# A change to a kernel

A Trainium2 kernel in raw Bass. Each change is traced through the code before it is run; then its result is given, and at the end why.

## The inputs

From the reference program:

~~~python
D_MODEL = 1024
BATCH = 1
SEQ = 256
DEPTH = 2
PLE_DIM = 256
D_FF = 2816
EPS = 1e-6
ROPE_THETA = 10000.0
RET_THETA = 10000.0
N_NORMS = 7
A_HEADS = 4
A_DK = 128
A_DV = 128
A_CHUNK = 64
B_Q_HEADS = 8
B_KV_HEADS = 2
B_HEAD_DIM = 64
B_WINDOW = 128
B_BLOCK = 128
C_HEADS = 4
C_DK = 256
C_DV = 512
C_CHUNK = 128
N_EVEN = (DEPTH + 1) // 2
N_ODD = DEPTH // 2
A_KW = A_HEADS * A_DK
A_VW = A_HEADS * A_DV
B_QW = B_Q_HEADS * B_HEAD_DIM
B_KW = B_KV_HEADS * B_HEAD_DIM
EVEN_SPLITS = [A_KW, 2 * A_KW, 2 * A_KW + A_VW, 2 * A_KW + 2 * A_VW, 2 * A_KW + 2 * A_VW + B_QW,
               2 * A_KW + 2 * A_VW + B_QW + B_KW]
EVEN_IN = 2 * A_KW + 2 * A_VW + B_QW + 2 * B_KW
EVEN_OUT = A_VW + B_QW
C_KW = C_HEADS * C_DK
C_VW = C_HEADS * C_DV
ODD_SPLITS = [C_KW, 2 * C_KW, 2 * C_KW + C_VW]
ODD_IN = 2 * C_KW + 2 * C_VW
ODD_OUT = C_VW
GRID_W = 64
CTX_LEN = 256
N_MIXERS = 3
POOL_WINDOWS = (2, 4, 8, 16)
POOL_GROUPS = 4
POOL_GW = D_MODEL // POOL_GROUPS
HEAD_DIM = 128
def setup_inputs(seed=0):
    out = dict(first_inputs(seed))
    for name, value in second_inputs(seed + 1).items():
        if name != "x":
            out[name + "_2"] = value
    return out
def setup_inputs(seed=0):
    import zlib
    import numpy as np
    out = dict(_drawn_inputs(seed))
    spreads = {}
    factors = {'hgrn_lb': 5.278,
     'ctx_2': 8.0,
     'ada_b_2': 2.848,
     'norm_g_2': 8.0,
     'pool_scale_2': 8.0,
     'attn_q_g_2': 8.0,
     'attn_k_g_2': 8.0,
     'final_g_2': 2.838}
    for name, (base, spread) in spreads.items():
        noise = np.random.default_rng([zlib.crc32(name.encode()), seed]).standard_normal(out[name].shape)
        drawn = base * np.exp(spread * noise) if base else spread * noise
        out[name] = __import__('jax').numpy.asarray(drawn.astype(out[name].dtype))
    for name, factor in factors.items():
        out[name] = (out[name] * factor).astype(out[name].dtype)
    return out
~~~

## The kernel

This version passes the check below. Parts that the changes do not touch are left out, as marked.

~~~python
from contextlib import ExitStack
import numpy as np
import concourse.bass as bass
from concourse import mybir
F32 = mybir.dt.float32
F32R = mybir.dt.float32r
I32 = mybir.dt.int32
ACT = mybir.ActivationFunctionType
ALU = mybir.AluOpType
AX_X = mybir.AxisListType.X
P = 128
D = 1024
KT = D // P
SEQ = 256
MT = SEQ // P
SLAB = 2048
NSLOT = 3
EPS = 1e-6
D_FF = 2816
FFN_STEPS = D_FF // 256
MLP_H = 4096
MLP_STEPS = MLP_H // 512
# ... lines 23 to 26 left out
ADA_STEPS = 12
# ... lines 28 to 71 left out
    def take(self):
        self.next += 1
        return self.back(1)
# ... lines 75 to 80 left out
def build(nc, T, out):
    with ExitStack() as ctx:
        def sb(name, shape, dt=F32):
            return ctx.enter_context(nc.sbuf_tensor(name, shape, dt))
        sems = {}
        def S(name):
            if name not in sems:
                sems[name] = ctx.enter_context(nc.semaphore(name))
            return sems[name]
# ... lines 90 to 92 left out
        h_lat = sb("h_lat", [P, MT, D])
        h_ctx = sb("h_ctx", [P, MT, D])
        xt_hi = sb("xt_hi", [P, KT, SEQ], F32R)
        xt_lo = sb("xt_lo", [P, KT, SEQ], F32R)
        ht_hi = sb("ht_hi", [P, 4, SEQ], F32R)
        ht_lo = sb("ht_lo", [P, 4, SEQ], F32R)
# ... lines 99 to 102 left out
        tmp = sb("tmp", [P, 2048])
        gain = sb("gain", [P, D])
# ... lines 105 to 110 left out
        mod = sb("mod", [P, 2, 2, 2, KT])
        rope_cos = sb("rope_cos", [P, MT, 160])
        rope_sin = sb("rope_sin", [P, MT, 160])
        ssq = sb("ssq", [P, 4, MT])
        rstd = sb("rstd", [P, 4, MT])
# ... lines 116 to 122 stand in the diff
        ident = const[:, C_IDENT:C_TRI]
        def acc(m):
            return ps[:, 2 * m:2 * m + 2, :].rearrange("p b n -> p (b n)")
        def bank(b):
            return ps[:, b, :]
        def region(a, *shape):
            n = int(np.prod(shape))
            names = "abcde"[:len(shape)]
            spec = f"p ({' '.join(names)}) -> p {' '.join(names)}"
            return arena[:, a:a + n].rearrange(spec, **dict(zip(names, shape)))
        def cut(ap, *shape):
            names = "abcde"[:len(shape)]
            spec = f"p ({' '.join(names)}) -> p {' '.join(names)}"
            return ap.rearrange(spec, **dict(zip(names, shape)))
# ... lines 137 to 163 left out
        junk = arena[:, 14336:15360]
# ... lines 165 to 168 left out
        z_s = gate_s
# ... lines 170 to 209 left out
        xn_c = region(5632, MT, D)
        xn_l = region(10240, MT, D)
# ... lines 212 to 214 left out
        C = region(9280, 2, SEQ + 2 * PAD)
# ... lines 216 to 221 stand in the diff
        kT_a = region(2048, 2, 4, SEQ)
        qT_a = cut(tmp[:], 8, SEQ)
        rope_tab = (region(4096, 4, MT, 64), region(9728, 4, MT, 64))
        rope_t = region(5632, 2, 256)
        YCK = region(7680, MT, 512)
# ... lines 227 to 231 left out
        final_g = table[:]
# ... lines 233 to 245 left out
        def _(sp):
# ... lines 247 to 310 left out
                def step(i):
                    load(block4(w1, 0, (i + 1) * 512))
                    load(block4(w1, 1, (i + 1) * 512))
                    load(wide(w2, 4 * i))
                    load(wide(w2, 4 * i + 2))
# ... lines 316 to 334 left out
            for j in range(4):
# ... lines 336 to 344 stand in the diff
            n = {k: 0 for k in ("x", "x2", "epi", "pj", "xn", "mlp")}
            def three(dst, a_hi, a_lo, slot, c0, width, start, stop):
                hi, lo = w_hi[:, slot, c0:c0 + width], w_lo[:, slot, c0:c0 + width]
                pe.matmul(dst, a_hi, hi, start=start, stop=False)
                pe.matmul(dst, a_hi, lo, start=False, stop=False)
                return pe.matmul(dst, a_lo, hi, start=False, stop=stop)
            def slab(slot, uses, half):
                pe.wait_ge(S(f"lo{slot}"), 2 * uses - 1 + half)
# ... lines 353 to 411 left out
            def tile_rows(m, slot, a_hi, a_lo, k0, k, first=False, final=False, b0=None):
                for h in range(2):
                    last = three(bank((2 * m if b0 is None else b0) + h), a_hi[:, k0 + k, m * P:(m + 1) * P],
                                 a_lo[:, k0 + k, m * P:(m + 1) * P], slot, k * 1024 + h * 512, 512, first, final)
                if m:
                    last.then_inc(S(f"used{slot}"), 1)
                return last
            def last_rows(k0, a_hi=xt_hi, a_lo=xt_lo, fill=True):
                slots = (ring.take(), ring.take())
                for m in range(MT):
                    for k in range(4):
# ... lines 423 to 427 left out
                        last = tile_rows(m, slot, a_hi, a_lo, k0 + k // 2 * 2, k % 2, final=k == 3)
# ... lines 429 to 434 stand in the diff
            def hidden(tag, j, tiles):
                pe.wait_ge(S(tag + "h1"), 2 * j + 2)
                for b in range(tiles // 2):
                    for k in range(2):
                        for m in range(MT):
                            c = (2 * b + k) * P
                            last = turn(ps[:, 6 + b, k * SEQ + m * P:k * SEQ + (m + 1) * P], h1[:, m, c:c + P])
                    last.then_inc(S(tag + "ht_ps"), 1)
# ... lines 443 to 468 left out
            def gate_row(l, part, v, halves, b0):
                pe.wait_ge(S("mod_set"), l + 1)
                for half in halves:
                    for k in range(4):
                        g = ada_of(l, part, v)[:, 4 * half + k:4 * half + k + 1].to_broadcast([P, P])
                        last = pe.matmul(ps[:, b0 + half, k * P:(k + 1) * P], g, ident, start=True, stop=True)
                    last.then_inc(S("gate_ps"), 1)
# ... lines 476 to 499 left out
            def ctx_job_read(i):
                if i == 0:
                    pe.wait_ge(S("gate_set"), 2)
# ... lines 503 to 506 left out
            def xn_fill(m, src, b0=6):
                for b in range(2):
                    if n["x2"]:
                        pe.wait_ge(S("x2_t"), 2 * n["x2"] - 1 + b)
                    for k in range(4):
                        c = (4 * b + k) * P
# ... lines 513 to 527 stand in the diff
                                     slot, k % 4 * 512, 512, k == 0, k == KT - 1)
                        if m and k % 2:
                            last.then_inc(S(f"used{slot}"), 1)
                    if m == 0:
                        last.then_inc(S(sig0), 1)
            def ffn(run, out0=4):
                base = FFN_STEPS * run
                ada = ADA_STEPS * run
                if out0 == 0:
                    pe.wait_ge(S("acc_free"), 4 * n["epi"] - 2)
# ... lines 538 to 573 left out
                last.then_inc(S("acc0"), 1)
# ... lines 575 to 583 left out
            vec_rows = tmp[:, 0:384].rearrange("p (j n) -> p j n", j=3)
# ... lines 585 to 591 stand in the diff
            def even_chunk(c, width, jobs):
# ... lines 593 to 595 left out
                out0 = 4 + 2 * (c % 2)
                per = 2048 // width
                if width == 512:
                    slots = (ring.take(), ring.take())
                else:
                    slots = (ring.take(),)
# ... lines 602 to 900 left out
            pe.wait_ge(S("y_lo"), 8)
# ... lines 902 to 910 stand in the diff
                        for b in range(2):
# ... lines 912 to 922 left out
                            if k == KT - 1 and b == 0:
                                last.then_inc(S("m_up0"), 1)
                        last.then_inc(S(f"used{slot}"), 1)
# ... lines 926 to 934 stand in the diff
                    job(i)
                    pe.wait_ge(S("m_ht"), 2 * (base + i) + 1)
                    add_rows(ht_hi, ht_lo, 0, i == 0, False)
                    pe.wait_ge(S("m_ht"), 2 * (base + i) + 2)
# ... lines 939 to 946 stand in the diff
                add_rows(ht_hi, ht_lo, 0, False, False)
                job(MLP_STEPS)
                pe.wait_ge(S("m_ht"), 2 * (base + MLP_STEPS))
                add_rows(ht_hi, ht_lo, 2, False, True)
# ... lines 951 to 957 stand in the diff
                elif i < 3:
# ... lines 959 to 972 left out
            def lat_job_read(i):
                if i == 0:
                    pe.wait_ge(S("gate_set"), 4)
# ... lines 976 to 979 left out
                elif i == 5:
# ... lines 981 to 987 stand in the diff
                elif i == 1:
                    gate_row(1, 2, 0, (0, 1), 6)
# ... lines 990 to 994 left out
            def gate_job_read(i):
                if i < 2:
                    pe.wait_ge(S("gate_set"), 8 + 2 * i)
# ... lines 998 to 1045 left out
            pe.wait_ge(S("x2_lo"), 2 * n["x2"])
            up(4, "pj0")
            def lat_fill():
                wait_xn()
# ... lines 1050 to 1058 stand in the diff
            up(6, "pj0")
            pe.wait_ge(S("a_rope"), 1)
# ... lines 1061 to 1065 left out
            turn_heads(YQ[0], 0)
            chunk_free(5)
# ... lines 1068 to 1074 stand in the diff
            pe.wait_ge(S("a_rope"), 3)
# ... lines 1076 to 1111 left out
            out_rows(0, 3).then_inc(S("acc0"), 1)
            n["epi"] += 1
            out_rows(1, 2)
# ... lines 1115 to 1132 stand in the diff
            n = {k: 0 for k in ("x", "x2", "sq", "epi", "pj", "gate", "pool", "mlp")}
            def split_half(slot, uses, half):
# ... lines 1135 to 1138 left out
                act.activation(w_hi[:, slot, c], raw[:, slot, c], ACT.Copy).then_inc(S(f"hi{slot}"), 1)
            def split(halves=(0, 1)):
# ... lines 1141 to 1155 stand in the diff
                for i in range(i0, i1):
# ... lines 1157 to 1159 left out
                    else:
                        act.wait_ge(S("x_lo"), base + i - 1)
# ... lines 1162 to 1164 left out
            def x_high_as_is(m, b, b0=6):
                act.wait_ge(S("x_ps"), 4 * n["x"] + 2 * m + b + 1)
# ... lines 1167 to 1187 stand in the diff
                    x_high_as_is(1, b, 4)
            def gate_copy(dst, half, b):
                act.wait_ge(S("gate_ps"), n["gate"] + 1)
                n["gate"] += 1
                act.activation(dst[:, half * 512:(half + 1) * 512], bank(b), ACT.Copy).then_inc(S("gate_set"), 1)
            def xn_tile0(h, xn):
# ... lines 1194 to 1202 stand in the diff
                if n["pool"]:
# ... lines 1204 to 1212 left out
            def x2_turn(scale, bias, b0=6):
# ... lines 1214 to 1227 left out
            def acc_when_done(m):
                if m == 0:
                    act.wait_ge(S("acc0"), n["epi"] + 1)
                else:
                    wait_used(3)
                return acc(m)
            def gain_of(l, j):
                c = (l * N_NORMS + j) * KT
                return norm_t[:, c:c + KT]
# ... lines 1237 to 1239 left out
            def ffn(run, out0=4):
# ... lines 1241 to 1254 left out
                def turned(i):
                    act.wait_ge(S("f_ht_ps"), base + i + 1)
                    act.activation(ht_hi[:, 2 * (i % 2):2 * (i % 2) + 2, :], cut(bank(6), 2, SEQ),
                                   ACT.Copy).then_inc(S("f_ht_hi"), 1)
# ... lines 1259 to 1289 left out
                if run % 2:
                    act.wait_ge(S("pt_ps"), l + 1)
                    act.activation(pt_hi[:], cut(bank(5), 2, SEQ), ACT.Copy).then_inc(S("pt_hi"), 1)
                ada_row(run)
                if run == 3:
                    xn_tile0(h_ctx, xn_c)
# ... lines 1296 to 1302 stand in the diff
            act.dma_start(a[0:32, 2, :], T["norm_g_2"].rearrange("l n (k c) -> (l n k) c", c=P)).then_inc(S("vec_in"), 16)
# ... lines 1304 to 1333 left out
            def evict(c, m, func=ACT.Copy, scale=None):
                chunk_done(c, m)
                col, width = EVEN_CHUNKS[c]
                return act.activation(Ye[:, m, col:col + width], ps[:, 4 + 2 * (c % 2) + m, 0:width], func,
                                      scale=rstd[:, k, m:m + 1] if scale is None else scale)
# ... lines 1339 to 1392 left out
            def o_squares(m):
                act.wait_ge(S("e_o"), m + 3)
                for h in range(4):
                    i = 4 * m + h
                    last = act.activation(o_junk[:, i, :], ps[:, 4 + m, h * P:(h + 1) * P], ACT.Square,
                                          accum_out=ssq_h[:, i:i + 1])
# ... lines 1399 to 1413 left out
            def ple(l):
                for _ in range(4):
                    split()
                def gate_when_done(m):
                    src = acc_when_done(m)
# ... lines 1419 to 1425 stand in the diff
                split((1,))
                if l:
                    mods = (scale_of(0, 1, 1), ada_of(0, 3, 1))
# ... lines 1429 to 1498 left out
            def mlp(job, b0=4, last=False):
                base = MLP_STEPS * n["mlp"]
                n["mlp"] += 1
                def turned(j):
                    for half in range(2):
                        if j == base:
                            act.wait_ge(S("m_ht_ps"), 2 * j // MLP_STEPS + half + 1)
                        else:
                            act.wait_ge(S("m_h1"), 2 * j + half + 1)
                            wait_used(4 - half)
                        act.activation(ht_hi[:, 2 * half:2 * half + 2, :],
                                       cut(bank(6 + half) if j == base else h1[:, half, :], 2, SEQ),
                                       ACT.Copy).then_inc(S("m_ht_hi"), 1)
                def relu(j, k_back, b0=4):
                    for m in range(MT):
                        if m == 0:
                            act.wait_ge(S("m_up0"), j + 1)
                        else:
# ... lines 1517 to 1526 stand in the diff
                    relu(base + i + 1, 3)
                    job(i)
# ... lines 1529 to 1534 left out
                    split()
# ... lines 1536 to 1543 stand in the diff
                elif i < 3 and i > 0:
# ... lines 1545 to 1551 left out
                elif i == 7:
                    for _ in range(4):
                        x2_turn(scale_of(0, 1, 0), ada_of(0, 3, 0))
# ... lines 1555 to 1562 stand in the diff
                elif i == 1:
                    act.wait_ge(S("acc_free"), 4 * 9)
                    gate_copy(table, 0, 6)
                    gate_copy(table, 1, 7)
                elif i == 7:
# ... lines 1568 to 1574 stand in the diff
                for m in range(MT):
                    for h in range(4):
                        i = cols + 4 * m + h
                        last = act.activation(junk[:, (4 * m + h) * P:(4 * m + h) * P + P], y[:, m, h * P:(h + 1) * P], ACT.Square,
                                              accum_out=ssq_h[:, i:i + 1])
                last.then_inc(S("a_sq"), 1)
            def evict(c, to):
                act.wait_ge(S("pj0"), n["pj"] + c + 1)
                act.activation(to, bank(4 + 2 * (c % 2)), ACT.Copy).then_inc(S("pj_act"), 1)
# ... lines 1584 to 1594 left out
            def turned_weights(b):
                for j in (0, 2):
                    act.wait_ge(S("a_pT"), 4 * b + j + 1)
                    act.activation(PT_a[b % 2][:, j], cut(bank(4 * (b % 2) + j), 4, P),
                                   ACT.Copy).then_inc(S("a_PTa"), 1)
            mods = (scale_of(1, 0, 0), ada_of(1, 0, 0))
# ... lines 1601 to 1603 left out
            evict(0, YCK[:, 0])
            split()
# ... lines 1606 to 1617 stand in the diff
            head_squares(YK, 2, 24)
# ... lines 1619 to 1651 left out
            mods = (scale_of(1, 1, 0), ada_of(1, 3, 0))
# ... lines 1653 to 1672 stand in the diff
            n = {k: 0 for k in ("x", "x2", "sq", "epi", "pj", "ple", "step", "pool", "y", "mlp")}
            TT = dve.tensor_tensor
            def step(ins):
                n["step"] += 1
                ins.then_inc(S("dve_step"), 1)
                dve.wait_ge(S("dve_step"), n["step"])
# ... lines 1679 to 1683 left out
            def split(halves=(0, 1)):
                slot, uses = ring.back(1) if halves == (1,) else ring.take()
                for half in halves:
                    split_half(slot, uses, half)
# ... lines 1688 to 1709 left out
                tile_product(m, half, acc(m), "acc_free")
# ... lines 1711 to 1722 left out
                tile_update(0, "acc_free", done)
# ... lines 1724 to 1730 left out
                tile_update(1, "acc_free", done)
# ... lines 1732 to 1738 left out
                tile_update(0, "acc_free", done)
# ... lines 1740 to 1745 left out
                tile_update(1, "acc_free", done)
# ... lines 1747 to 1750 left out
            def gain_of(l, j):
                c = (l * N_NORMS + j) * KT
                return norm_t[:, c:c + KT]
# ... lines 1754 to 1812 left out
            def ffn(run, out0=4):
# ... lines 1814 to 1823 left out
                def ht_low(i):
                    dve.wait_ge(S("f_ht_hi"), base + i + 1)
                    half = slice(2 * (i % 2), 2 * (i % 2) + 2)
                    TT(ht_lo[:, half, :], cut(bank(6), 2, SEQ), ht_hi[:, half, :].bitcast(F32),
                       ALU.subtract).then_inc(S("f_ht"), 1)
                gated(base, out0)
                split()
                for i in range(FFN_STEPS - 1):
# ... lines 1832 to 1835 left out
                    if run == 0 and i == 5:
                        top = tmp[:, 0:512]
# ... lines 1838 to 1844 stand in the diff
                        step(TT(lb, lb_in[:, 0], top, ALU.mult))
                        step(dve.tensor_scalar(homlb, lb, -0.5, 0.5, ALU.mult, ALU.add))
# ... lines 1847 to 1865 left out
                if run % 2:
# ... lines 1867 to 1873 stand in the diff
            dve.wait_ge(S("silu_c"), 1)
# ... lines 1875 to 2170 left out
            def mlp(job, b0=4, last=False):
                base = MLP_STEPS * n["mlp"]
                n["mlp"] += 1
                def squared_relu(j, b0=4):
                    for m in range(MT):
                        dve.wait_ge(S("m_relu"), 2 * j + m + 1)
                        if j > base:
                            dve.wait_ge(S("m_ht"), 2 * j + m - 1)
                        TT(h1[:, m, :], bank(b0 + m), relu_s[:, m, :], ALU.mult).then_inc(S("m_h1"), 1)
                def ht_low(j):
                    for half in range(2):
                        dve.wait_ge(S("m_ht_hi"), 2 * j + half + 1)
                        TT(ht_lo[:, 2 * half:2 * half + 2, :],
# ... lines 2184 to 2193 stand in the diff
                    squared_relu(base + i + 1)
                    job(i)
# ... lines 2196 to 2198 left out
                if not last:
                    job(MLP_STEPS - 1)
# ... lines 2201 to 2207 stand in the diff
                        pool_sums(xn_l, g)
                elif i in (3, 4):
                    dve.wait_ge(S("gate_set"), 4)
# ... lines 2211 to 2219 left out
            mlp(lat_job, b0=0)
# ... lines 2221 to 2232 stand in the diff
                slot, uses = ring.back(k_back)
                dve.wait_ge(S(f"used{slot}"), 2 * uses)
                dve.tensor_copy(to, bank(5 + 2 * (c % 2))).then_inc(S("pj_dve"), 1)
            def key_norm(y, cols, count):
                dve.wait_ge(S("rstd_h"), count)
                yh = y.rearrange("p m (h d) -> p (m h) d", d=P)
                return TT(yh, yh, rstd_h[:, cols].unsqueeze(2).to_broadcast([P, 8, P]), ALU.mult)
            def rope_heads(y, tab, c):
# ... lines 2241 to 2244 left out
                for m in range(MT):
                    x = y[:, m].rearrange("p (h s x d) -> p h s x d", h=4, s=2, x=2)
                    x1, x2 = x[:, :, :, 0, :], x[:, :, :, 1, :]
# ... lines 2248 to 2280 left out
            split()
# ... lines 2282 to 2296 stand in the diff
            step(key_norm(YK, slice(24, 32), 7))
# ... lines 2298 to 2324 left out
            for b in range(2):
# ... lines 2326 to 2357 stand in the diff
            def step(ins):
                n["step"] += 1
                ins.then_inc(S("pool_step"), 1)
                pool.wait_ge(S("pool_step"), n["step"])
# ... lines 2362 to 2371 stand in the diff
                    tile_scale(m, factor)
            def head_scale(cols, width):
                step(pool.tensor_scalar(rstd_h[:, cols], ssq_h[:, cols], 1.0 / width, EPS, ALU.mult, ALU.add))
                pool.tensor_tensor(rstd_h[:, cols], rstd_h[:, cols], minus_half[:, cols],
                                   ALU.pow).then_inc(S("rstd_h"), 1)
            def load_gain(l, j):
                if n["epi"]:
                    pool.wait_ge(S("h_upd"), 4 * n["epi"])
                n["epi"] += 1
                pool.dma_start(gain[:], T["norm_g"][l, j].partition_broadcast(P)).then_inc(S("gain_in"), 16)
# ... lines 2382 to 2485 left out
            for i, cols in enumerate((0, 24, 8, 16)):
                pool.wait_ge(S("a_sq"), i + 1)
                head_scale(slice(cols, cols + 8), 128)
# ... lines 2489 to 2495 stand in the diff
          "pool_w_2", "pool_scale_2", "attn_w_qkv_2", "attn_w_o_2", "attn_q_g_2", "attn_k_g_2", "final_g_2")
# ... lines 2497 to 2509 left out
~~~

## The check

Each version is built for the chip and then run in the instruction-level simulator with its race detector on. The run must end, and the outputs must be finite and agree with the reference within bounds. A version can fail by a data race, a semaphore race, a deadlock, NaN or inf, wrong values, a read of memory that it has not written, or a refusal by the build. The simulator fills memory that was never written with NaN and refuses most reads of bytes that still belong to an earlier tile. The race detector takes semaphore waits and drains, with what follows from them, as order. Queue order serves between TensorE's matmuls and transposes, except in the row-tile case below; on another engine it does not order a compute instruction's write after an earlier compute instruction's read, whatever the distance. It also counts as data races, when nothing orders them, two engines on one PSUM bank and 32-partition quadrant, reads included; two matmuls from different row tiles of one tiling mode into one bank and quadrant; and two Pool instructions in which different Q7 cores both read or both write the same 16 partitions, the cores being counted from each operand's start partition. A wait on an engine's compute instruction covers its earlier compute instructions. Most reads of SBUF or PSUM bytes last written under another tensor's name are refused, padding included.

## Change 1, to the kernel above

~~~diff
--- before.py
+++ after.py
@@ -116,7 +116,6 @@
         ssq_h = sb("ssq_h", [P, 32])
         rstd_h = sb("rstd_h", [P, 32])
         minus_half = sb("minus_half", [P, 32])
-        zeros = sb("zeros", [P, 512], mybir.dt.bfloat16)
         pos_i = sb("pos_i", [P, MT], I32)
         small = sb("small", [P, 256])
         ps = ctx.enter_context(nc.psum_tensor("ps", [P, 8, 512], F32))
@@ -216,6 +215,7 @@
         t_x = region(12288, 2, 4, P)
         relu_s = region(13312, MT, 512)
         out_t = region(8192, MT, D)
+        f_t = region(5632, MT, D)
         VL = region(0, MT, 512)
         VC = region(1024, MT, 512)
         qk_g = cut(arena[:, 1024:1280], 2, P)
@@ -336,9 +336,11 @@
                 load(wide(T["attn_w_o_2"][0], 2 * j))
             mlp(1)
             for m in range(MT):
-                sp.wait_ge(S("out_ready"), m + 1)
-                sp.dma_start(out[0, m * P:(m + 1) * P], out_t[:, m]).then_inc(S("stored"), 16)
-            sp.wait_ge(S("stored"), 32)
+                for half, sig in ((0, "out_ready"), (1, "out_ready1")):
+                    c = slice(512 * half, 512 * half + 512)
+                    sp.wait_ge(S(sig), m + 1)
+                    sp.dma_start(out[0, m * P:(m + 1) * P, c], out_t[:, m, c]).then_inc(S("stored"), 16)
+            sp.wait_ge(S("stored"), 64)
         @block.tensor
         def _(pe):
             ring = Ring()
@@ -429,6 +431,20 @@
                     if m == 0:
                         last.then_inc(S("acc0"), 1)
                         n["epi"] += 1
+            def final_rows(split):
+                slots = (ring.take(), ring.take())
+                for k in range(4):
+                    pe.wait_ge(S("m_ht"), split - 1 + k // 2)
+                    slot, uses = slots[k // 2]
+                    slab(slot, uses, k % 2)
+                    last = tile_rows(0, slot, ht_hi, ht_lo, k // 2 * 2, k % 2, final=k == 3)
+                last.then_inc(S("acc0"), 1)
+                for h in range(2):
+                    for k in range(4):
+                        slot, uses = slots[k // 2]
+                        last = three(bank(2 + h), ht_hi[:, k, P:2 * P], ht_lo[:, k, P:2 * P], slot,
+                                     k % 2 * 1024 + h * 512, 512, False, k == 3)
+                    last.then_inc(S("acc0"), 1)
             def acc_is_free():
                 if n["epi"]:
                     pe.wait_ge(S("acc_free"), 4 * n["epi"])
@@ -513,15 +529,15 @@
                         last = turn(ps[:, b0 + b, k * P:(k + 1) * P], src[:, m, c:c + P])
                     last.then_inc(S("x2_ps"), 1)
                 n["x2"] += 1
-            def up_tiles(out0, sig0, f=None, at=(), do=None):
+            def up_tiles(out0, sig0, f=None, at={}):
                 slots = (ring.take(), ring.take())
                 for m in range(MT):
                     for k in range(KT):
                         slot, uses = slots[k // 4]
                         if m == 0 and k % 2 == 0:
                             slab(slot, uses, k // 2 % 2)
-                        if (m, k) == at:
-                            do()
+                        if (m, k) in at:
+                            at[m, k]()
                         if f is not None:
                             pe.wait_ge(S("x2_lo"), 2 * (f + m) + k // 4 + 1)
                         last = three(bank(out0 + m), xt_hi[:, k, m * P:(m + 1) * P], xt_lo[:, k, m * P:(m + 1) * P],
@@ -585,7 +601,6 @@
             for j, rows_j in enumerate((112, 96, 56)):
                 turn(ps[:, j, 0:rows_j], vec_rows[0:rows_j, j, :]).then_inc(S("vec_ps"), 1)
             pe.wait_ge(S("x_in0"), 16)
-            pe.wait_ge(S("zeros_set"), 1)
             pe.wait_ge(S("vec_set"), 3)
             x_fill(0)
             ffn(0)
@@ -902,9 +917,14 @@
             last_rows(0, ht_hi, ht_lo)
             ffn(3)
             ple(1)
-            def up_turned(j):
-                pe.wait_ge(S("m_h1"), 2 * j + 2)
+            def up_turned(j, between=None):
+                if between is None:
+                    pe.wait_ge(S("m_h1"), 2 * j + 2)
+                elif j:
+                    pe.wait_ge(S("m_h1"), 2 * j)
                 for half in range(2):
+                    if half and between is not None:
+                        between()
                     slot, uses = ring.take()
                     for quarter in range(2):
                         slab(slot, uses, quarter)
@@ -926,9 +946,8 @@
             def mlp(job, job_read, last=False):
                 base = MLP_STEPS * n["mlp"]
                 n["mlp"] += 1
-                hidden("m_", base, 4)
                 for i in range(MLP_STEPS - 1):
-                    up_turned(base + i)
+                    up_turned(base + i, (lambda: hidden("m_", base, 4)) if i == 0 else None)
                     if i == 0:
                         acc_is_free()
                         pe.wait_ge(S("m_ht"), 2 * base + 2)
@@ -939,8 +958,7 @@
                     add_rows(ht_hi, ht_lo, 2, False, False)
                     job_read(i)
                 if last:
-                    pe.wait_ge(S("m_ht"), 2 * (base + MLP_STEPS))
-                    last_rows(0, ht_hi, ht_lo, fill=False)
+                    final_rows(2 * (base + MLP_STEPS))
                     return
                 job(MLP_STEPS - 1)
                 pe.wait_ge(S("m_ht"), 2 * (base + MLP_STEPS) - 1)
@@ -951,7 +969,8 @@
                 n["epi"] += 1
             f = n["x2"] - 1
             pe.wait_ge(S("acc_free"), 4 * n["epi"] - 2)
-            up_tiles(0, "m_up0", f, (0, 2), lambda: xn_fill(1, xn_c))
+            up_tiles(0, "m_up0", f, {(0, 2): lambda: xn_fill(1, xn_c)})
+            pe.wait_ge(S("z_ready"), 4)
             def lat_job(i):
                 if i == 0:
                     gate_row(0, 2, 0, (0, 1), 6)
@@ -981,7 +1000,7 @@
                     pe.wait_ge(S("gate_set"), 6)
             mlp(lat_job, lat_job_read)
             pe.wait_ge(S("x2_lo"), 2 * n["x2"])
-            up(4, "m_up0")
+            up(6, "m_up0")
             def gate_job(i):
                 if i == 0:
                     gate_row(0, 5, 0, (0, 1), 6)
@@ -1050,9 +1069,9 @@
                 acc_is_free()
                 xn_fill(0, xn_l, b0=0)
             f = n["x2"]
-            up_tiles(6, "pj0", at=(1, 6), do=lat_fill)
+            up_tiles(6, "pj0", at={(1, 0): lat_fill, (1, 6): lambda: xn_fill(1, xn_l, b0=2)})
             chunk_free(2)
-            up_tiles(4, "pj0", f, (0, 2), lambda: xn_fill(1, xn_l, b0=2))
+            up_tiles(4, "pj0", f)
             pe.wait_ge(S("a_kc"), 1)
             turn_heads(YCK, 0)
             chunk_free(3)
@@ -1068,7 +1087,7 @@
             def first_scores():
                 pe.wait_ge(S("a_T"), 6)
                 scores(0)
-            up_tiles(6, "pj0", at=(1, 0), do=first_scores)
+            up_tiles(6, "pj0", at={(1, 0): first_scores})
             n["pj"] += 6
             pe.wait_ge(S("pj_act"), n["pj"] - 1)
             pe.wait_ge(S("pj_dve"), n["pj"] - 1)
@@ -1115,18 +1134,18 @@
             out_rows(1, 3)
             def last_fill():
                 pe.wait_ge(S("xm"), 2)
-                xn_fill(1, xn_l)
+                xn_fill(1, xn_l, b0=4)
+            def no_job(i):
+                return
             f = n["x2"]
             pe.wait_ge(S("xm"), 1)
-            xn_fill(0, xn_l)
-            up_tiles(4, "m_up0", f, (0, 6), last_fill)
-            def last_gate(i):
-                if i == 0:
-                    gate_row(1, 5, 0, (0, 1), 6)
-            def last_gate_read(i):
-                if i == 0:
-                    pe.wait_ge(S("gate_set"), 12)
-            mlp(last_gate, last_gate_read, last=True)
+            xn_fill(0, xn_l, b0=4)
+            gate_row(1, 5, 0, (0, 1), 6)
+            pe.wait_ge(S("acc_free"), 4 * n["epi"] - 2)
+            up_tiles(0, "m_up0", f, {(0, 4): last_fill})
+            pe.wait_ge(S("x2_lo"), 2 * n["x2"])
+            pe.wait_ge(S("gate_set"), 12)
+            mlp(no_job, no_job, last=True)
         @block.scalar
         def _(act):
             ring = Ring()
@@ -1141,15 +1160,15 @@
                 slot, uses = ring.back(1) if halves == (1,) else ring.take()
                 for half in halves:
                     split_half(slot, uses, half)
-            def squares_of(m, src, scale=1.0):
+            def squares_of(m, src, scale=1.0 / 32):
                 if n["sq"] or m:
                     act.wait_ge(S("ssq"), 2 * n["sq"] + m)
                 act.activation(junk, src, ACT.Square, scale=scale,
                                accum_out=ssq[:, n["sq"] % 4, m:m + 1]).then_inc(S("ssq"), 1)
                 n["sq"] += m
-            def squares(src, scale=1.0):
+            def squares(src):
                 for m in range(MT):
-                    squares_of(m, src(m), scale)
+                    squares_of(m, src(m))
             def x_high(m, i0, i1, scale):
                 t = slice(m * P, (m + 1) * P)
                 base = 16 * n["x"] + 8 * m
@@ -1167,21 +1186,21 @@
                 act.activation(xt_hi[:, 4 * b:4 * b + 4, m * P:(m + 1) * P], cut(bank(b0 + b), 4, P),
                                ACT.Copy).then_inc(S("x_hi"), 4)
                 n["x"] += m and b
-            def handover(scale):
-                squares_of(0, acc_when_done(0))
+            def handover(scale, factor=1.0):
+                squares_of(0, acc_when_done(0), 1.0 / (32 * factor))
                 split()
                 x_high(0, 0, 4, scale)
-                squares_of(1, acc_when_done(1))
+                squares_of(1, acc_when_done(1), 1.0 / (32 * factor))
                 n["epi"] += 1
                 x_high(0, 4, KT, scale)
                 squares_of(0, h_lat[:, 0, :])
                 x_high(1, 0, KT, scale)
                 squares_of(1, h_lat[:, 1, :])
             def handover_to_ple():
-                squares_of(0, acc_when_done(0))
+                squares_of(0, acc_when_done(0), 1.0 / 16)
                 split()
                 x_high_as_is(0, 0)
-                squares_of(1, acc_when_done(1))
+                squares_of(1, acc_when_done(1), 1.0 / 16)
                 n["epi"] += 1
                 x_high_as_is(0, 1)
                 for b in range(2):
@@ -1194,9 +1213,11 @@
                 k = (n["sq"] - 1) % 4
                 act.wait_ge(S("rstd"), 2 * n["sq"])
                 act.activation(xn[:, 0, :], h[:, 0, :], ACT.Copy, scale=rstd[:, k, 0:1]).then_inc(S("xn_act"), 1)
-            def norm(h, upd, count, xn):
+            def squares_when(h, upd, count):
                 act.wait_ge(S(upd), count)
                 squares(lambda m: h[:, m, :])
+            def norm(h, upd, count, xn):
+                squares_when(h, upd, count)
                 xn_tile0(h, xn)
             def pool_in(v, g, b):
                 act.wait_ge(S("p_ps"), n["pool"] + 1)
@@ -1296,7 +1317,7 @@
                 if run % 2:
                     handover_to_ple()
                 else:
-                    handover(gain_of(l, 2))
+                    handover(gain_of(l, 2), 0.5)
             a = tmp[:, 0:384].rearrange("p (j n) -> p j n", j=3)
             act.dma_start(a[0:112, 0, :], T["norm_g"].rearrange("l n (k c) -> (l n k) c", c=P)).then_inc(S("vec_in"), 16)
             act.dma_start(a[0:96, 1, :], T["ada_b_2"].rearrange("l (k c) -> (l k) c", c=P)).then_inc(S("vec_in"), 16)
@@ -1419,7 +1440,7 @@
                     act.activation(gate_s[:, m, :], src, ACT.Tanh, scale=0.5).then_inc(S("acc_free"), 2)
                 def z_squares(m):
                     act.wait_ge(S("z_ready"), 2 * l + m + 1)
-                    squares_of(m, z_s[:, m, :], scale=0.5)
+                    squares_of(m, z_s[:, m, :])
                 gate_when_done(0)
                 split((0,))
                 z_squares(0)
@@ -1517,10 +1538,17 @@
                             wait_used(k_back)
                         act.activation(relu_s[:, m, :], bank(b0 + m), ACT.Relu).then_inc(S("m_relu"), 1)
                 split()
-                job(-1)
                 relu(base, 2, b0)
                 split()
-                for i in range(MLP_STEPS - 1):
+                job(-1)
+                split()
+                turned(base)
+                split()
+                relu(base + 1, 3)
+                job(0)
+                split()
+                split()
+                for i in range(1, MLP_STEPS - 1):
                     turned(base + i)
                     split()
                     split()
@@ -1536,8 +1564,9 @@
                 n["epi"] += 1
             def lat_job(i):
                 if i == -1:
-                    norm(h_lat, "h_upd", 4 * 8, xn_l)
+                    squares_when(h_lat, "h_upd", 4 * 8)
                 elif i == 0:
+                    xn_tile0(h_lat, xn_l)
                     act.wait_ge(S("z_used"), 8)
                     gate_copy(gain, 0, 6)
                     gate_copy(gain, 1, 7)
@@ -1555,8 +1584,9 @@
             mlp(lat_job, b0=0)
             def gate_job(i):
                 if i == -1:
-                    norm(h_ctx, "c_upd", 8, xn_c)
+                    squares_when(h_ctx, "c_upd", 8)
                 elif i == 0:
+                    xn_tile0(h_ctx, xn_c)
                     act.wait_ge(S("p_free"), 8)
                     gate_copy(gain, 0, 6)
                     gate_copy(gain, 1, 7)
@@ -1568,7 +1598,7 @@
                     act.wait_ge(S("mod_set"), 2)
                     for _ in range(4):
                         x2_turn(scale_of(1, 0, 1), ada_of(1, 0, 1))
-            mlp(gate_job)
+            mlp(gate_job, b0=6)
             def head_squares(y, c, cols):
                 act.wait_ge(S("pj_act"), n["pj"] + c + 1)
                 act.wait_ge(S("pj_dve"), n["pj"] + c + 1)
@@ -1606,12 +1636,12 @@
             head_squares(YCK, 0, 0)
             act.wait_ge(S("qk_tab"), 1)
             evict(1, VC[:, 0])
-            split()
             x2_turn(*mods, b0=0)
             x2_turn(*mods, b0=0)
             split()
             x2_turn(*mods, b0=2)
             x2_turn(*mods, b0=2)
+            split()
             evict(2, YK[:, 0])
             split()
             split()
@@ -1653,20 +1683,30 @@
             act.wait_ge(S("h_upd"), 4 * 10 + 2)
             squares_of(0, h_lat[:, 0, :])
             split()
+            x2_turn(*mods, b0=4)
+            x2_turn(*mods, b0=4)
             act.wait_ge(S("h_upd"), 4 * 11)
             squares_of(1, h_lat[:, 1, :])
             n["epi"] += 1
-            for _ in range(4):
-                x2_turn(*mods)
-            def last_gate(i):
-                if i == 0:
-                    act.wait_ge(S("acc_free"), 4 * 10)
-                    gate_copy(gain, 0, 6)
-                    gate_copy(gain, 1, 7)
-            mlp(last_gate, last=True)
+            act.wait_ge(S("acc_free"), 4 * 10)
+            gate_copy(gain, 0, 6)
+            gate_copy(gain, 1, 7)
+            x2_turn(*mods, b0=4)
+            x2_turn(*mods, b0=4)
+            def no_job(i):
+                return
+            mlp(no_job, b0=0, last=True)
             for m in range(MT):
-                act.wait_ge(S("h_upd"), 4 * 11 + 2 * m + 2)
-                squares_of(m, h_lat[:, m, :])
+                for half in range(2):
+                    i = 2 * m + half
+                    c = slice(512 * half, 512 * half + 512)
+                    act.wait_ge(S("h_upd"), 4 * 11 + i + 1)
+                    act.activation(junk[:, c], h_lat[:, m, c], ACT.Square, scale=1.0 / 32,
+                                   accum_out=ssq_h[:, i:i + 1]).then_inc(S("a_sq"), 1)
+            for m in range(MT):
+                act.wait_ge(S("rstd_h"), 9 + m + 1)
+                act.activation(out_t[:, m, 0:512], f_t[:, m, 0:512], ACT.Copy,
+                               scale=rstd_h[:, m:m + 1]).then_inc(S("out_ready"), 1)
         @block.vector
         def _(dve):
             ring = Ring()
@@ -1838,7 +1878,7 @@
                         dve.wait_ge(S("rows_in"), 64)
                         step(TT(top, lb_in[:, 0], lb_in[:, 1], ALU.max))
                         TT(lb_in, lb_in, over(top, 1, 2), ALU.subtract).then_inc(S("e_lb_in"), 1)
-                    if run == 0 and i == 9:
+                    if run == 0 and i == 8:
                         dve.wait_ge(S("e_lb_exp"), 1)
                         step(TT(top, lb_in[:, 0], lb_in[:, 1], ALU.add))
                         step(dve.reciprocal(top, top))
@@ -1867,7 +1907,6 @@
                     handover_to_ple()
                 else:
                     handover(gain_of(l, 2))
-            dve.memset(zeros[:], 0.0).then_inc(S("zeros_set"), 1)
             for j, (dst, w) in enumerate(((norm_t, 112), (adab_t, 96), (vec_t, 56))):
                 dve.wait_ge(S("vec_ps"), j + 1)
                 dve.tensor_copy(dst[:], ps[:, j, 0:w]).then_inc(S("vec_set"), 1)
@@ -2184,10 +2223,16 @@
                            cut(bank(6 + half) if j == base else h1[:, half, :], 2, SEQ),
                            ht_hi[:, 2 * half:2 * half + 2, :].bitcast(F32), ALU.subtract).then_inc(S("m_ht"), 1)
                 split()
-                job(-1)
                 squared_relu(base, b0)
                 split()
-                for i in range(MLP_STEPS - 1):
+                split()
+                ht_low(base)
+                split()
+                squared_relu(base + 1)
+                job(0)
+                split()
+                split()
+                for i in range(1, MLP_STEPS - 1):
                     ht_low(base + i)
                     split()
                     split()
@@ -2201,7 +2246,7 @@
                     split()
                     split()
             def lat_job(i):
-                if i == -1:
+                if i == 0:
                     xn_tile1(h_lat, xn_l)
                 elif i in (1, 2):
                     for g in (2 * i - 2, 2 * i - 1):
@@ -2221,12 +2266,12 @@
             for m in range(MT):
                 gated_add(m, h_ctx, table, 6, "c_upd", 3)
             def gate_job(i):
-                if i == -1:
+                if i == 0:
                     xn_tile1(h_ctx, xn_c)
                 elif i == 7:
                     for _ in range(4):
                         x2_split()
-            mlp(gate_job)
+            mlp(gate_job, b0=6)
             for m in range(MT):
                 gated_add(m, h_lat, gain, 8, "h_upd", 3)
             def evict(c, to, k_back):
@@ -2282,15 +2327,15 @@
             xn_tile1(h_lat, xn_l)
             evict(0, YCK[:, 1], 3)
             split()
-            key_norm(YCK, slice(0, 8), 6).then_inc(S("a_kc"), 1)
             split()
             x2_split()
             x2_split()
             dve.wait_ge(S("qk_tab"), 1)
-            evict(1, VC[:, 1], 3)
-            split()
+            evict(1, VC[:, 1], 2)
             x2_split()
             x2_split()
+            split()
+            key_norm(YCK, slice(0, 8), 6).then_inc(S("a_kc"), 1)
             split()
             evict(2, YK[:, 1], 3)
             split()
@@ -2326,32 +2371,39 @@
                 x_low_as_is(1, b, 6)
             split()
             split()
-            k = n["sq"] % 4
-            n["sq"] += 1
+            def scaled_tile(m):
+                dve.wait_ge(S("rstd"), 2 * n["sq"] + m + 1)
+                dve.tensor_scalar(xn_l[:, m, :], h_lat[:, m, :], rstd[:, n["sq"] % 4, m:m + 1], None,
+                                  ALU.mult).then_inc(S("xm"), 1)
             gated_add(0, h_lat, table, 10, "h_upd", 2)
+            scaled_tile(0)
             split((0,))
-            dve.wait_ge(S("rstd"), 2 * n["sq"] - 1)
-            dve.tensor_scalar(xn_l[:, 0, :], h_lat[:, 0, :], rstd[:, k, 0:1], None, ALU.mult).then_inc(S("xm"), 1)
-            split((1,))
             gated_add(1, h_lat, table, 10, "h_upd", 3)
             x2_split()
             x2_split()
-            dve.wait_ge(S("rstd"), 2 * n["sq"])
-            dve.tensor_scalar(xn_l[:, 1, :], h_lat[:, 1, :], rstd[:, k, 1:2], None, ALU.mult).then_inc(S("xm"), 1)
+            split((1,))
+            scaled_tile(1)
+            n["sq"] += 1
             x2_split()
             x2_split()
-            def last_gate(i):
+            def no_job(i):
                 return
-            mlp(last_gate, last=True)
-            k = n["sq"] % 4
-            n["sq"] += 1
+            mlp(no_job, b0=0, last=True)
+            dve.wait_ge(S("final_g_in"), 16)
+            dve.wait_ge(S("gate_set"), 12)
             for m in range(MT):
-                gated_add(m, h_lat, gain, 12, "h_upd", 1)
-            dve.wait_ge(S("final_g_in"), 16)
-            for m in range(MT):
-                dve.wait_ge(S("rstd"), 2 * n["sq"] - 1 + m)
-                dve.scalar_tensor_tensor(out_t[:, m], h_lat[:, m], rstd[:, k, m:m + 1], final_g, ALU.mult,
-                                         ALU.mult).then_inc(S("out_ready"), 1)
+                for half in range(2):
+                    c = slice(512 * half, 512 * half + 512)
+                    t = cut(tmp[:], 2, MT, 512)[:, half, m]
+                    dve.wait_ge(S("acc0"), n["epi"] + 1 + m * (half + 1))
+                    step(TT(t, bank(2 * m + half), gain[:, c], ALU.mult))
+                    TT(h_lat[:, m, c], h_lat[:, m, c], t, ALU.add).then_inc(S("h_upd"), 1)
+                    dve.wait_ge(S("h_upd"), 4 * 11 + 2 * m + half + 1)
+                    last = TT(f_t[:, m, c], h_lat[:, m, c], final_g[:, c], ALU.mult)
+                r = rstd_h[:, m:m + 1]
+                dve.wait_ge(S("rstd_h"), 9 + m + 1)
+                dve.tensor_scalar(out_t[:, m, 512:1024], f_t[:, m, 512:1024], r, None,
+                                  ALU.mult).then_inc(S("out_ready1"), 1)
         @block.gpsimd
         def _(pool):
             n = {k: 0 for k in ("sq", "epi", "step")}
@@ -2362,10 +2414,8 @@
             def tile_scale(m, factor=1.0):
                 k = n["sq"] % 4
                 pool.wait_ge(S("ssq"), 2 * n["sq"] + m + 1)
-                r = rstd[:, k, m:m + 1]
-                step(pool.tensor_scalar(r, ssq[:, k, m:m + 1], 1.0 / (D * factor ** 2), EPS / factor ** 2,
-                                        ALU.mult, ALU.add))
-                pool.tensor_tensor(r, r, minus_half[:, 0:1], ALU.pow).then_inc(S("rstd"), 1)
+                pool.tensor_scalar(rstd[:, k, m:m + 1], ssq[:, k, m:m + 1], EPS / factor ** 2, -0.5,
+                                   ALU.add, ALU.pow).then_inc(S("rstd"), 1)
                 n["sq"] += m
             def token_scale(factor=1.0):
                 for m in range(MT):
@@ -2489,7 +2539,11 @@
             token_scale()
             pool.wait_ge(S("acc_free"), 4 * 11)
             pool.dma_start(final_g, T["final_g_2"].partition_broadcast(P)).then_inc(S("final_g_in"), 16)
-            token_scale()
+            for m in range(MT):
+                pool.wait_ge(S("a_sq"), 4 + 2 * m + 2)
+                r = rstd_h[:, m:m + 1]
+                step(pool.tensor_tensor(r, ssq_h[:, 2 * m:2 * m + 1], ssq_h[:, 2 * m + 1:2 * m + 2], ALU.add))
+                pool.tensor_scalar(r, r, EPS, -0.5, ALU.add, ALU.pow).then_inc(S("rstd_h"), 1)
 INPUTS = ("x", "p", "positions", "norm_g", "ffn1_w_in", "ffn1_w_out", "ffn2_w_in", "ffn2_w_out", "ple_w_proj",
           "ple_w_gate", "even_w_in", "even_w_out", "hgrn_lb", "hgrn_onorm_g", "attn_sinks", "odd_w_in", "odd_w_out",
           "ret_onorm_g", "c_2", "ctx_2", "c_ctx_2", "ada_w_2", "ada_b_2", "norm_g_2", "mlp_w1_2", "mlp_w2_2",
~~~

### Trace

1. Hunks in order.
- `zeros` tile, its memset and the PE wait on `zeros_set`: all three removed.
- `f_t = region(5632, MT, D)`: arena 5632..7680.
- SP: four half-row stores, on `out_ready` and `out_ready1`, total 64.
- PE: `final_rows` with three `acc0` increments; `up_tiles` takes a dict `at`; `up_turned` gets `between`; `hidden` moves between the two halves of the first `up_turned`; a `z_ready` wait; `up(6, "m_up0")`; layer-1 projection fills move to (1,0) and (1,6); the last MLP uses banks 0,1 for its up product, 4,5 for fills and 6,7 for the gate.
- ACT: square scale 1/32; `handover` factor; reordered MLP start; `squares_when`; moved split around `evict(1)`; final half squares and half outputs.
- DVE: same MLP reorder; i == 8 for the lower bound; `evict(1, VC[:, 1], 2)` and moved splits; `scaled_tile`; new epilogue through `tmp`, `f_t`, `out_t`.
- Pool: `tile_scale` in one instruction; final scale through `rstd_h`.

2. Scales. The sum of (x/32)^2 over 1024 elements is the mean, so adding EPS and raising to -0.5 gives the old rstd at factor 1. At factor 0.5, 1/(32·0.5) = 1/16 gives 4·mean, and EPS/0.25 matches. For `z_squares`, the old scale 0.5 under Pool factor 0.5 gave mean(z²) + 4·EPS, and the new 1/32 gives the same. The Pool call for z is left out; the two forms agree if its factor is 0.5. `tensor_scalar` on Pool has SBUF operands and immediates only. No fault shown.

3. MLP start. Are the slots in order? Call the first four slots after the up product A, B, C, D. PE: half 0 uses A, then `hidden`, then half 1 uses B. ACT: split A, relu(base), split B, job(-1), split C, `turned(base)`, split D, relu(base + 1, 3). With D taken, back(3) is B, the last slot of `up_turned`. C reuses the slot of the last up slab, which is free by then; D needs A, released by half 0 before `hidden`. `hidden` waits `m_h1 >= 2*base + 2`, which needs only A's split first on DVE. No cycle. With `up(6, ...)`, `hidden` overwrites banks 6,7 only after both `m_h1` increments, that is after the DVE reads. Closed by `pe.wait_ge(S(tag + "h1"), 2 * j + 2)`.

4. Layer-1 projection on PE. `f = n["x2"]`, then chunk 1 is `up_tiles(6, "pj0", at={(1, 0): lat_fill, (1, 6): ...xn_fill(1, xn_l, b0=2)})`, and chunk 2 is `up_tiles(4, "pj0", f)`. Chunk 2 waits in every k on `x2_lo >= 2 * (f + m) + k // 4 + 1`. Row tile 0 needs 2f+1 and 2f+2; row tile 1 at k = 0 needs 2f+3. Fill 0 yields two DVE `x2_split` calls (2f+1, 2f+2), and fill 1 yields the next two (2f+3, 2f+4).

5. Slots on DVE. `evict` reads row tile 1 after `slot, uses = ring.back(k_back)` and `dve.wait_ge(S(f"used{slot}"), 2 * uses)`. Let T slots be taken at `evict(0, YCK[:, 1], 3)`; back(3) is T-2. `pj0` is signalled by row tile 0 only, so row tile 1 of chunk 0 is covered by this wait alone. Chunk 0's last slot is therefore T-2 (no later one could be safe in the passing code), and each `up_tiles` takes two, so chunk 1 has T-1 and T, and chunk 2 has T+1 and T+2.
The old sequence was evict(0), two splits, two x2_split, evict(1, ..., 3). With T+2 taken, back(3) is T: chunk 1's last slot. Then two more splits and evict(2, ..., 3) give T+2, chunk 2's last. The old constants agree.

6. The new sequence is evict(0), `split()`, `split()`, two `x2_split()`, then `evict(1, VC[:, 1], 2)`. The number of splits before it is still two: only `key_norm` left that gap, and the removed `split()` stood after evict(1). So T+2 slots are taken and back(2) is T+1, chunk 2's first slot. Does the excess wait merely delay? `used` for T+1 rises only in `if m and k % 2`, at m = 1, k = 1 and k = 3 of chunk 2. Both increments are demanded by `2 * uses`.

7. Can PE reach m = 1 of chunk 2? It first needs `x2_lo >= 2*(f+1)+1 = 2f+3`. DVE has made 2f+2 before evict(1). The x2_split calls that make 2f+3 stand directly after evict(1) in DVE's program. DVE waits for used(T+1), PE waits for `x2_lo`, and neither can advance.

8. Could a different slot count rescue this? If chunk 1 ended at T+1, the old `evict(1, VC[:, 1], 3)` would have read its bank before the last matmuls of row tile 1, with the earlier x2_splits covering only a fill at (1,6) of that same tile. The passing kernel excludes that. If chunk 1 ended earlier than T, back(2) would still lie in a later chunk. The lines of `back` are left out, but `take` returning `self.back(1)` fixes its direction. ACT's `evict` waits on `pj0`, and its x2_turn calls do not raise `x2_lo`. The cycle stands.

9. Last MLP fills. At (0,4) PE has already waited for half 0 of the second slab, then waits `xm >= 2`. DVE does `split((0,))` before tile 1's `gated_add`, and `split((1,))` and `scaled_tile(1)` follow without needing PE beyond fill 0. Half 1 is demanded only at k = 6. `gate_row` into banks 6,7 follows `xm >= 1`, which comes after DVE's `x_low_as_is` reads. No cycle.

10. Final counts. `acc0`: m = 0 needs epi+1, m = 1 needs epi+2 and epi+3, matching the three increments of `final_rows`. `rstd_h` stood at 9 after the head scales, so 10 and 11 fit; `a_sq` stood at 4, so 6 and 8 fit. ACT's junk halves for m = 1 repeat those of m = 0; the order runs a_sq, Pool, `rstd_h >= 10`, DVE, `h_upd`, ACT, so they are ordered.

11. `f_t`. Half 0 is covered for ACT by the half-1 `h_upd` increment, issued later on DVE. Half 1 is written by `last = TT(f_t[:, m, c], ...)` with no increment, and read next by `dve.tensor_scalar(out_t[:, m, 512:1024], f_t[:, m, 512:1024], ...)`. The intervening `rstd_h` wait descends from the `h_upd` increment made before that write. The Trainium skill's VectorE page states that the drain does not make a same-engine read after write safe. This is a second fault, an unordered read, but at the very end.

12. Ranking. The cycle of steps 6 and 7 is met in the layer-1 projection on every schedule; the unordered `f_t` read lies after it and is not reached. The forecast is a hang, DVE at evict(1) and PE at row tile 1 of chunk 2.

Verdict before the run: it deadlocks (chance of passing: 4 in 100).

### Result

The version was refused by the build.

~~~text
AssertionError: tensor_scalar on nc.gpsimd: op0=add and op1=pow must each be one of bypass, add, subtract, mult, max, min, is_equal, is_gt, is_ge, is_le, is_lt, the Pool engine's TENSOR_SCALAR op set (neuron-cc: NCC_IXCG966 "Instruction engine check failed (Pool)"; a bit-vector op pair is a Vector-engine-only form there, NCC_IBIR766). not_equal and the bit-vector ops run on nc.vector.tensor_scalar; divide, pow, mod and abs_max on neither engine's tensor_scalar
  line 2407, in build: @block.gpsimd
  line 2434, in _: token_scale()
  line 2422, in token_scale: tile_scale(m, factor)
  line 2417, in tile_scale: pool.tensor_scalar(rstd[:, k, m:m + 1], ssq[:, k, m:m + 1], EPS / factor ** 2, -0.5,
~~~

## Trying a fix

The build refuses Pool `tensor_scalar` with op0=add and op1=pow: pow is outside that instruction's op set. The change fused `tile_scale` into such a form, reached through `token_scale()`, and used it again for `rstd_h` in the final loop. Step 2 passed it after looking only at operands. The repair must supply the add by `tensor_scalar`, a `step`, then the old `tensor_tensor` pow with `minus_half`, keeping the new scales and counts. Two faults behind it are mended too. Steps 6 and 7: with T+2 slots taken, `evict(1, VC[:, 1], 2)` waits for T+1, whose release needs later `x2_split` calls; chunk 1 ends at T, so 3 is right. Step 11: the half-1 `f_t` product needs a `step` before `tensor_scalar` reads it.

~~~diff
--- before.py
+++ after.py
@@ -2332,5 +2332,5 @@
             x2_split()
             dve.wait_ge(S("qk_tab"), 1)
-            evict(1, VC[:, 1], 2)
+            evict(1, VC[:, 1], 3)
             x2_split()
             x2_split()
@@ -2400,5 +2400,5 @@
                     TT(h_lat[:, m, c], h_lat[:, m, c], t, ALU.add).then_inc(S("h_upd"), 1)
                     dve.wait_ge(S("h_upd"), 4 * 11 + 2 * m + half + 1)
-                    last = TT(f_t[:, m, c], h_lat[:, m, c], final_g[:, c], ALU.mult)
+                    step(TT(f_t[:, m, c], h_lat[:, m, c], final_g[:, c], ALU.mult))
                 r = rstd_h[:, m:m + 1]
                 dve.wait_ge(S("rstd_h"), 9 + m + 1)
@@ -2415,6 +2415,7 @@
                 k = n["sq"] % 4
                 pool.wait_ge(S("ssq"), 2 * n["sq"] + m + 1)
-                pool.tensor_scalar(rstd[:, k, m:m + 1], ssq[:, k, m:m + 1], EPS / factor ** 2, -0.5,
-                                   ALU.add, ALU.pow).then_inc(S("rstd"), 1)
+                r = rstd[:, k, m:m + 1]
+                step(pool.tensor_scalar(r, ssq[:, k, m:m + 1], 1.0, EPS / factor ** 2, ALU.mult, ALU.add))
+                pool.tensor_tensor(r, r, minus_half[:, 0:1], ALU.pow).then_inc(S("rstd"), 1)
                 n["sq"] += m
             def token_scale(factor=1.0):
@@ -2544,5 +2545,6 @@
                 r = rstd_h[:, m:m + 1]
                 step(pool.tensor_tensor(r, ssq_h[:, 2 * m:2 * m + 1], ssq_h[:, 2 * m + 1:2 * m + 2], ALU.add))
-                pool.tensor_scalar(r, r, EPS, -0.5, ALU.add, ALU.pow).then_inc(S("rstd_h"), 1)
+                step(pool.tensor_scalar(r, r, 1.0, EPS, ALU.mult, ALU.add))
+                pool.tensor_tensor(r, r, minus_half[:, 0:1], ALU.pow).then_inc(S("rstd_h"), 1)
 INPUTS = ("x", "p", "positions", "norm_g", "ffn1_w_in", "ffn1_w_out", "ffn2_w_in", "ffn2_w_out", "ple_w_proj",
           "ple_w_gate", "even_w_in", "even_w_out", "hgrn_lb", "hgrn_onorm_g", "attn_sinks", "odd_w_in", "odd_w_out",
~~~

Both scales return to operations that the passing kernel built, and `rstd` and `rstd_h` still rise once per tile. The extra `pool_step` and `dve_step` increments are each awaited at once, so their counts stay in line. The wait at evict(1) now ends with chunk 1, before the later `x2_split` calls. The remaining risk lies in the moved fills, the early `xt_hi` overwrite, and arena bytes of `f_t`, some of whose other users are left out. Chance of passing: 62 in 100.

The patched version passed the check.

The run confirms that the four edits together pass; it was the simulator's check, not a chip. The patch cures the refusal and keeps the change's scales, but gives up the one-instruction form of `tile_scale`. No run tested the `evict(1, VC[:, 1], 3)` or `f_t` hunk alone, so neither is proven. The `step` on half 0 of `f_t` is more order than needed. "Step 2 passed it after looking only at operands" is false: it also worked through the arithmetic of the scales.

## Why change 1 failed

A Pool `tensor_scalar` may use an ALU op only if that instruction's own op set holds it, and the builder asserts this while it records the Pool block. The rule comes from the message alone. Before the change the power was taken by `pool.tensor_tensor(r, r, minus_half[:, 0:1], ALU.pow)`, and the `tensor_scalar` ahead of it held nothing but `ALU.mult, ALU.add`, so both instructions were accepted.

On a chip. The build refuses this version, so no program exists and nothing reaches a chip.

The trace in hindsight. The failing place is step 2. It worked through the mean and EPS arithmetic and noted, rightly, that "`tensor_scalar` on Pool has SBUF operands and immediates only", but then closed with "No fault shown". Memory and operand kind were checked; the op pair was not. The removed lines gave the hint: the old code split the work and kept a whole tile, `minus_half`, for the power. Step 10 checked the epilogue's counts and also passed over its op pair.

Step 12 forecast a hang, which is false for this version: a build refusal precedes any run.

The unordered `f_t` read of step 11 follows from the printed lines. The cycle of steps 6 and 7 also rests on the left-out bodies of `back` and `x2_split`, whose behaviour is inferred from their use. Neither was met in a run. The patched version has neither: `evict(1, VC[:, 1], 3)` looks back 3 slots again, and the `f_t` write is followed by a wait on its own `dve_step` increment.

To carry over. When a change gives a `tensor_scalar` a new ALU op, check each op against that instruction's allowed set on its engine, not only the algebra and the operands. Here `pow` was accepted in Pool's `tensor_tensor` and refused in its `tensor_scalar`. By the message, moving the fused form to `nc.vector.tensor_scalar` would be refused too.
